# A change to a kernel

A Trainium2 kernel in raw Bass for eight cores. Each change is traced through the code before it is run; then its result is given, and at the end why.

## The inputs

From the reference program:

~~~python
D_MODEL = 1024
BATCH = 8
SEQ = 2048
DEPTH = 4
N_META = 16
MIX_W = D_MODEL
ATT_W = MIX_W // 2
REC_W = MIX_W - ATT_W
ATT_HEAD_DIM = 64
N_ATT_HEADS = ATT_W // ATT_HEAD_DIM
N_REC_BLOCKS = 8
REC_BLOCK = REC_W // N_REC_BLOCKS
CONV_WIDTH = 4
RG_C = 8.0
D_FF = 4 * D_MODEL
Q_BLOCK = 128
NORM_EPS = 1e-6
D_IN = 3 * ATT_W + N_ATT_HEADS + 2 * REC_W
def setup_inputs(seed: int = 0) -> dict:
    key = jax.random.key(seed)
    ks = jax.random.split(key, 24)
    f32 = jnp.float32
    L = DEPTH
    nrm = lambda k, shape, s: (jax.random.normal(k, shape, f32) * s)
    x = jax.random.normal(ks[0], (BATCH, SEQ, D_MODEL), f32)
    meta = nrm(ks[1], (N_META, D_MODEL), 1.0)
    attn_norm_g = 1.0 + nrm(ks[2], (L, D_MODEL), 0.02)
    w_in = nrm(ks[3], (L, D_MODEL, D_IN), D_MODEL ** -0.5)
    b_f = jax.random.uniform(ks[4], (L, N_ATT_HEADS), f32, 1.0, 5.0)
    conv_w = nrm(ks[5], (L, CONV_WIDTH, REC_W), CONV_WIDTH ** -0.5)
    conv_b = nrm(ks[6], (L, REC_W), 0.02)
    w_gate_a = nrm(ks[7], (L, N_REC_BLOCKS, REC_BLOCK, REC_BLOCK), REC_BLOCK ** -0.5)
    b_gate_a = nrm(ks[8], (L, REC_W), 0.02)
    w_gate_x = nrm(ks[9], (L, N_REC_BLOCKS, REC_BLOCK, REC_BLOCK), REC_BLOCK ** -0.5)
    b_gate_x = nrm(ks[10], (L, REC_W), 0.02)
    u = jax.random.uniform(ks[11], (L, REC_W), f32, 0.9, 0.999)
    a_base = u ** (1.0 / RG_C)
    lru_L = jnp.log(a_base) - jnp.log1p(-a_base)
    attn_out_g = 1.0 + nrm(ks[12], (L, ATT_W), 0.02)
    rec_out_g = 1.0 + nrm(ks[13], (L, REC_W), 0.02)
    w_out = nrm(ks[14], (L, MIX_W, D_MODEL), (MIX_W * 2 * DEPTH) ** -0.5)
    mlp_norm_g = 1.0 + nrm(ks[15], (L, D_MODEL), 0.02)
    w_up = nrm(ks[16], (L, D_MODEL, D_FF), D_MODEL ** -0.5)
    w_down = nrm(ks[17], (L, D_FF, D_MODEL), (D_FF * 2 * DEPTH) ** -0.5)
    final_g = 1.0 + nrm(ks[18], (D_MODEL,), 0.02)
    return {"x": x, "meta": meta, "attn_norm_g": attn_norm_g, "w_in": w_in,
            "b_f": b_f, "conv_w": conv_w, "conv_b": conv_b,
            "w_gate_a": w_gate_a, "b_gate_a": b_gate_a,
            "w_gate_x": w_gate_x, "b_gate_x": b_gate_x, "lru_L": lru_L,
            "attn_out_g": attn_out_g, "rec_out_g": rec_out_g, "w_out": w_out,
            "mlp_norm_g": mlp_norm_g, "w_up": w_up, "w_down": w_down,
            "final_g": final_g}
~~~

## The kernel

This version passes the check below. Parts that the changes do not touch are left out, as marked.

~~~python
import numpy as np
import concourse.bass as bass
import concourse.mybir as mybir
from concourse.bass_utils import run_bass_kernel_spmd
F32 = mybir.dt.float32
BF16 = mybir.dt.bfloat16
AF = mybir.ActivationFunctionType
ALU = mybir.AluOpType
DEPTH = 4
T = 2064
S = 2048
D = 1024
# ... lines 13 to 17 left out
TT = [(0, 512), (512, 512), (1024, 512), (1536, 384), (1920, 144)]
BACK = (4, 3, 2, 1, 0)
KT = [(128 * i, 128) for i in range(16)] + [(2048, 16)]
# ... lines 21 to 23 left out
class Count:
    def __init__(self, nc, name, keys, step=1):
        self.sem = nc.alloc_semaphore(name)
        self.step = step
        self.at = {}
# ... lines 29 to 33 left out
    def up(self, key):
        self.done += self.step
        assert self.at[key] == self.done, (key, self.at[key], self.done)
        return self.sem, self.step
# ... lines 38 to 44 left out
    def wait_ge(self, sem, val):
        if self.had.get(sem.name, 0) < val:
            self.had[sem.name] = val
            self.e.wait_ge(sem, val)
# ... lines 49 to 126 left out
def att_order():
    slots, fill, first = [], {}, {}
    for J in BACK:
        first[J] = len(slots)
        keys = [i for i, (k0, _) in enumerate(KT) if k0 < sum(TT[J])]
        if J == 4:
            keys = [tuple(keys[i:i + 2]) for i in range(0, len(keys), 2)]
        else:
            keys = [(i,) for i in keys]
# ... lines 136 to 163 stand in the diff
    if k0 < t0:
        return 0, 0
    return k0 - t0, nk
UNITS = []
# ... lines 168 to 174 left out
UIDX = {k: i for i, k in enumerate(UNITS)}
# ... lines 176 to 178 left out
for _j, (_l, _name, _g, _u) in enumerate(UNITS):
# ... lines 180 to 192 left out
def build():
    nc = bass.Bass("TRN2", target_bir_lowering=False)
    nl = DEPTH
# ... lines 196 to 203 left out
    hsp = nc.dram_tensor("hsp", [5, 128, 4096], F32, kind="Internal").ap()
# ... lines 205 to 209 left out
    HQ = sb("HQ", [128, 8 * T], F32)
    H = [HQ[:, 8 * t0:8 * (t0 + n)].rearrange("p (c t) -> p c t", t=n) for t0, n in TT]
    Q = [HQ[:, 8 * t0:8 * t0 + 4 * n].bitcast(BF16).rearrange("p (h t) -> p h t", t=n) for t0, n in TT]
    K = [HQ[:, 8 * t0 + 4 * n:8 * t0 + 8 * n].bitcast(BF16).rearrange("p (h t) -> p h t", t=n) for t0, n in TT]
    ZT = sb("ZT", [128, 8, T], BF16)
    HID = sb("HID", [128, 8, T], BF16)
    HIDf = HID.rearrange("p c t -> p (c t)")
# ... lines 217 to 235 left out
    PSA = nc.alloc_psum_tensor("ps", [128, 8, 512], F32).ap()
    PS = [PSA[:, i] for i in range(8)]
    off = [0]
    def take(shape, dtype):
        n = int(np.prod(shape[1:]))
        nb = (n * (4 if dtype == F32 else 2) + 31) // 32 * 32
        assert off[0] + nb <= arena_bytes, (off[0], nb, arena_bytes)
        a = ARENA[:, off[0] // 4:(off[0] + nb) // 4]
        off[0] += nb
        if dtype != F32:
            a = a.bitcast(dtype)
        a = a[:, 0:n]
        return a.rearrange("p (a b) -> p a b", b=shape[2]) if len(shape) == 3 else a
    STL = [take([128, 1024], F32) for _ in range(2)]
    off[0] = 0
    RX = take([128, 4, 515], F32)
    RC = take([128, 4, 512], F32)
    RCB = take([128, 4, 512], BF16)
    RSQ = take([128, 4, 512], BF16)
    RRS = take([128, 512], F32)
# ... lines 256 to 262 stand in the diff
    RL = [take([128, 512], F32) for _ in range(4)]
    FSQ = [take([128, 512], BF16) for _ in range(3)]
    FRS = take([128, 512], F32)
    MRf = MR.rearrange("p c t -> p (c t)").bitcast(F32)
    STO = [MRf[:, 1024 * i:1024 * i + 1024] for i in range(2)]
    FY = [MRf[:, 2048 + 1024 * i:3072 + 1024 * i].rearrange("p (c t) -> p c t", t=128) for i in range(2)]
# ... lines 269 to 275 stand in the diff
    FP = [FPa[:, k] for k in range(3)]
    V = HIDf[:, 0:17 * 768].rearrange("p (i c) -> p i c", c=768)
    Vh = HIDf[:, 0:17 * 768].rearrange("p (i a b d) -> p i a b d", a=4, b=3, d=64)
    C = lambda name, keys, step=1: Count(nc, name, keys, step)
    layers = range(nl)
# ... lines 281 to 284 left out
    HSP = [C("s_hsp%d" % j, layers, 16) for j in range(5)]
    HRE = [C("s_hre%d" % j, layers, 16) for j in range(5)]
    FQK = C("s_fqk", layers, 16 * 10)
    FON = C("s_fones", [0], 16 * 8)
    FSP = C("s_fsp", layers, 16 * 2)
    GL = [C("s_gate%d" % i, [l for l in layers if l % 2 == i], 16 * 17) for i in range(2)]
# ... lines 291 to 300 left out
    NIDX = {k: i for i, k in enumerate(norms)}
    NA = C("s_nrm_act", [(m, kc) for m in norms for kc in (range(10) if m[1] == 0 else (8, 9))])
# ... lines 303 to 315 left out
    KVD = C("s_v_dve", [(l, i) for l in layers for i in range(17) if i % 2 == 1])
    KFP = C("s_f_pe", [(l, ti) for l in layers for ti in range(5)])
    KFA = C("s_f_act", [(l, ti) for l in layers for ti in range(6)])
    KFD = C("s_f_dve", [(l, k) for l in layers for k in ("c", "p0", "d0", "p1", "d1", "p2")])
# ... lines 320 to 336 stand in the diff
    KUD = C("s_up_dve", [(l,) + k for l in layers for k in ups])
    UPS = list(UPI)
    dns = [(l, g) + k for l in layers for g in range(4) for k in down_order(l, g)]
    DNI = {k: i for i, k in enumerate(dns)}
# ... lines 341 to 349 left out
        t0, n = TT[ti]
        return [(t0 // 128 + b, t0 + 128 * b, min(128, n - 128 * b)) for b in range((n + 127) // 128)]
    def last_of(unit):
# ... lines 353 to 361 left out
        if name == "up":
            return KUP[l, g, u, 1, 0]
        return KDP[l, g, u, 1, 0 if g < 3 else 4]
    def weights(eng, l, name, g, u):
        j = UIDX[l, name, g, u]
        eng.wait_ge(*WL[WSLOT[j]][j])
        return WB[WSLOT[j]]
    def hready(eng, l, which, kc, t0, n):
# ... lines 370 to 375 left out
        elif which == 1:
            eng.wait_ge(*KPD[l, win_of(t0), kc])
        else:
            eng.wait_ge(*KDD[l - 1, 3, kc // 2, kc % 2, win_of(t0)])
# ... lines 380 to 386 stand in the diff
    def blocks_upto(ti):
        return blocks_of(ti)[-1][0]
    def pool():
        e = Once(nc.gpsimd)
# ... lines 391 to 395 left out
        for a, sg, how in ((neg_bf, -1, ALU.is_gt), (id_f, 1, ALU.is_equal), (id_bf, 1, ALU.is_equal)):
            e.wait_ge(*CONST[10])
            nc.gpsimd.affine_select(out=a, in_=a, pattern=[[sg, 128]], compare_op=how, fill=0.0,
# ... lines 399 to 418 left out
        def load_gates(l):
# ... lines 420 to 423 left out
            sem = GL[i].up(l)[0]
            for q in range(2):
                for dst, srcw in ((GA[i], w_ga), (GX[i], w_gx)):
                    for nn in range(4):
                        nc.gpsimd.dma_start(out=dst[64 * q:64 * q + 64, nn, 64 * q:64 * q + 64],
                                            in_=srcw[l, 2 * nn + q]).then_inc(sem, 16)
            nc.gpsimd.dma_start(out=WF[i], in_=w_in[l, :, 1536:1544].rearrange("(kc p) c -> p kc c", p=128)).then_inc(sem, 16)
        load_gates(0)
        load_units(NWB)
        for l in layers:
# ... lines 434 to 437 left out
            if l + 1 < nl:
# ... lines 439 to 444 left out
            if l + 1 < nl:
                load_units(UIDX[l + 1, "xr", 0, 0] + NWB)
    def sp():
        e = Once(nc.sync)
        def load_params(l):
            i = l % 2
# ... lines 451 to 457 stand in the diff
            for j, (t0, n) in enumerate(TT):
                if l == 0:
                    e.wait_ge(*LA_[blocks_upto(j)])
# ... lines 461 to 463 left out
                nc.sync.dma_start(out=hsp[j, :, 0:8 * n], in_=HQ[:, 8 * t0:8 * (t0 + n)]).then_inc(*HSP[j].up(l))
        def gate_rows(l):
            sem = FQK.up(l)[0]
# ... lines 467 to 472 left out
            nc.sync.dma_start(out=fk[3:6].rearrange("k h t -> h k t"), in_=FPa).then_inc(FSP.sem, 16)
            e.wait_ge(*FSP[l])
            for j, (t0, n) in enumerate(TT):
                e.wait_ge(*HSP[j][l])
# ... lines 477 to 488 stand in the diff
                e.wait_ge(*LT[i - 2, 1])
            nc.sync.dma_start(out=STL[i % 2][0:n, :], in_=hin[t0:t0 + n, :]).then_inc(*HIN[i % 2].up(i))
        e.wait_ge(*CONST.all)
        sem = FON.up(0)[0]
        for dst, src in ((fq[3:6], ones_bf), (fk[0:3], mones_bf)):
            rows = dst.rearrange("k h t -> (k h t)").rearrange("(r c) -> r c", c=128)
            for r0, nr in ((0, 128), (128, 128), (256, 128), (384, 3)):
                nc.sync.dma_start(out=rows[r0:r0 + nr], in_=src[0:nr, :]).then_inc(sem, 16)
# ... lines 497 to 503 stand in the diff
        for b, (t0, n) in enumerate(KT):
            e.wait_ge(*KS0[b])
            e.wait_ge(*KS1[b])
# ... lines 507 to 512 left out
    def pe():
        e = Once(nc.tensor)
        mm_ = nc.tensor.matmul
        e.wait_ge(*CONST.all)
        def norm(m):
            l, which, j = m
            n = TT[j][1]
            ps = PS[norm_bank(m)]
            if which == 0 and l > 0 and j < 2:
                e.wait_ge(*KUA[UPS[160 * l - 1]])
            elif which == 0 and j >= 2:
                e.wait_ge(*NA[(l, which, j - 2), 8])
            for kc in range(8):
                if which == 0:
                    e.wait_ge(*NA[m, kc])
# ... lines 528 to 531 left out
        def zready(l, which, t0, n):
            e.wait_ge(*ND[(l, which, win_of(t0 + n - 1)), 7])
        for i, (t0, n) in enumerate(KT):
# ... lines 535 to 548 left out
        for l in layers:
            par = l % 2
            def xy(step, n, c):
# ... lines 552 to 555 left out
                if k < 2 and l == 0:
                    e.wait_ge(*NA[(0, 0, 4 - k), 8])
# ... lines 558 to 567 left out
            def gate(n, c):
# ... lines 569 to 581 left out
                else:
                    e.wait_ge(*KUA[UPS[160 * l - 1]])
# ... lines 584 to 594 left out
            def fill(it):
# ... lines 596 to 610 left out
                else:
                    _, w_, u, mm, ti = it
# ... lines 613 to 616 left out
                    x.then_inc(*KQP.up((l, w_, u, mm, ti)))
# ... lines 618 to 667 left out
            def scores(t):
                _, J, p, keys = ITEMS[t]
                ps2 = PSA[:, 2 * (t % 2):2 * (t % 2) + 2]
                n = TT[J][1]
                for z, i in enumerate(keys):
                    k0, nk = KT[i]
                    q0, nd = att_cols(J, i)
                    w = win_of(k0)
                    k0 -= TT[w][0]
                    for ab in range(2):
                        h = 2 * p + ab
                        ps = ps2[0:nk, z, ab * n:ab * n + n] if J == 4 else ps2[0:nk, ab, 0:n]
                        x = mm_(ps[:, q0:n], lhsT=K[w][0:70, h, k0:k0 + nk], rhs=Q[J][0:70, h, q0:n], start=True, stop=(nd == 0))
                        if nd > 0:
                            x = mm_(ps[:, q0:q0 + nd], lhsT=id_bf[:, 0:nk], rhs=neg_bf[:, 0:nd], start=False, stop=True)
                x.then_inc(*KSP.up((l, t)))
            def attnorm(t):
                J = ITEMS[t][1]
                n = TT[J][1]
                e.wait_ge(*KOD[l, GRP.index((J, 3)), 1])
                for c in range(4):
                    x = mm_(PS[2 * (t % 2)][:, 0:n], lhsT=ones_bf, rhs=ASQ[:, c, 0:n], start=(c == 0), stop=(c == 3))
                x.then_inc(*KSP.up((l, t)))
            def values(t):
                _, J, p, keys = ITEMS[t]
# ... lines 693 to 726 stand in the diff
                elif t >= 2 and ITEMS[t - 2][0] == "n":
                    e.wait_ge(*KNA[l, ITEMS[t - 2][1]])
                if ITEMS[t][0] == "s":
                    scores(t)
                elif ITEMS[t][0] == "n":
                    attnorm(t)
                if t >= 2 and ITEMS[t - 2][0] == "s":
# ... lines 734 to 759 stand in the diff
                    w = weights(e, l, "dn", g, u)
                    e.wait_ge(*KUD[l, g, 3, 1, ti])
                    if k - 160 * l < 4:
                        e.wait_ge(*NA[(l, 1, 0), 8])
                    else:
                        e.wait_ge(*KDD[dns[k - 4]])
                    for kc in range(8):
# ... lines 767 to 773 stand in the diff
    def pe_finish(e, ti):
        t0, n = TT[ti]
        for kc in range(8):
# ... lines 777 to 779 left out
            elif kc == 0:
                e.wait_ge(*KUA[UPS[-1]])
            nc.tensor.matmul(PS[3][:, 0:n], lhsT=ones_bf, rhs=FSQ[(8 * ti + kc) % 3][:, 0:n], start=(kc == 0), stop=(kc == 7)).then_inc(
                *KSS.up((ti, kc)))
        for b, tb, nb in blocks_of(ti):
            for g in range(2):
                q = 2 * b + g
                p3 = PS[q % 3].rearrange("p (a b) -> p a b", b=128)
# ... lines 788 to 796 left out
    def act():
        e = Once(nc.scalar)
        act_ = nc.scalar.activation
        e.wait_ge(*CONST.all)
        def norm(m):
            l, which, j = m
            t0, n = TT[j]
            for kc in range(8):
# ... lines 805 to 807 left out
                act_(out=NSQ[:, kc, 0:n], in_=H[j][:, kc, :], func=AF.Square).then_inc(*NA.up((m, kc)))
            normexp(m)
        def normexp(m):
            l, which, j = m
            n = TT[j][1]
            e.wait_ge(*NP[m])
            if NIDX[m] > 0:
                e.wait_ge(*ND[norms[NIDX[m] - 1], 7])
            act_(out=NRS[:, 0:n], in_=PS[norm_bank(m)][:, 0:n], func=AF.Ln, bias=EPSB, scale=1.0 / D).then_inc(*NA.up((m, 8)))
            e.wait_ge(*NA[m, 8])
            act_(out=NRS[:, 0:n], in_=NRS[:, 0:n], func=AF.Exp, scale=-0.5).then_inc(*NA.up((m, 9)))
        for i, (t0, n) in enumerate(KT):
# ... lines 820 to 822 left out
            act_(out=H[w][:, 0:4, t0 - TT[w][0]:t0 - TT[w][0] + n], in_=ps3[:, :, 0:n], func=AF.Copy).then_inc(*LA_.up(i))
# ... lines 824 to 826 left out
        for l in layers:
            par = l % 2
            PP = PPt[par]
# ... lines 830 to 832 left out
            act_(out=SM[:, 16:20], in_=PP[:, 28:32], func=AF.Exp, scale=-1.0).then_inc(*KRA.up((l, "sp1")))
            e.wait_ge(*KRA[l, "sp1"])
            act_(out=SM[:, 16:20], in_=SM[:, 16:20], func=AF.Ln, bias=1.0).then_inc(*KRA.up((l, "sp2")))
            def xcopy(n, c):
# ... lines 837 to 842 left out
                else:
                    e.wait_ge(*KUD[UPS[160 * l - 1]])
                act_(out=RX[:, c, 3:3 + N], in_=PS[4 + XY.index(("xr", n, c)) % 2][:, 0:N], func=AF.Copy).then_inc(*KRA.up((l, "x", n, c)))
            def evict(it):
                t0, n = TT[it[-1]]
                ps = PS[6 + FILLS.index(it) % 2]
                if it[0] == "f":
                    e.wait_ge(*KFP[l, it[1]])
                    e.wait_ge(*KRD[l, "sm2", -1])
                    for j in range(2):
                        e.wait_ge(*HSP[j][l])
# ... lines 854 to 858 left out
                else:
                    _, w_, u, mm, ti = it
# ... lines 861 to 864 left out
                    act_(out=dst[0:64, 4 * u + 2 * mm, :], in_=ps[0:64, 0:n], func=AF.Copy).then_inc(*KQA.up((l, w_, u, mm, ti)))
                    act_(out=dst[0:64, 4 * u + 2 * mm + 1, :], in_=ps[64:128, 0:n], func=AF.Copy).then_inc(*KQB.up((l, w_, u, mm, ti)))
            def sqr(n):
# ... lines 868 to 871 left out
                act_(out=RSQ[:, :, 0:N], in_=RG[:, :, 0:N], func=AF.Square).then_inc(*KRA.up((l, "sqr", n)))
            def recnorm(n):
# ... lines 874 to 877 left out
                act_(out=RRS[:, 0:N], in_=PS[0][:, 0:N], func=AF.Ln, bias=EPSB, scale=1.0 / 512).then_inc(*KRA.up((l, "n1", n)))
                e.wait_ge(*KRA[l, "n1", n])
                act_(out=RRS[:, 0:N], in_=RRS[:, 0:N], func=AF.Exp, scale=-0.5).then_inc(*KRA.up((l, "n2", n)))
            def gelu(n, c):
# ... lines 882 to 886 left out
                act_(out=RG[:, c, 0:N], in_=PS[4 + XY.index(("yr", n, c)) % 2][:, 0:N], func=AF.Gelu_apprx_tanh).then_inc(*KRA.up((l, "gelu", n, c)))
# ... lines 888 to 893 left out
            for n in range(5):
                N = TT[n][1]
                for c in range(4):
# ... lines 897 to 903 left out
                    act_(out=RA[:, c, 0:N], in_=PS[b][:, 0:N], func=AF.Tanh, bias=SM[:, 8 + c:9 + c], scale=0.5).then_inc(*KRA.up((l, "r", n, c)))
                    act_(out=RI[:, c, 0:N], in_=PS[b + 1][:, 0:N], func=AF.Tanh, bias=SM[:, 12 + c:13 + c], scale=0.5).then_inc(
                        *KRA.up((l, "i", n, c)))
                for c in range(4):
                    e.wait_ge(*KRA[l, "r", n, c])
                    act_(out=RA[:, c, 0:N], in_=RA[:, c, 0:N], func=AF.Exp, bias=SM[:, c:c + 1], scale=SM[:, c:c + 1]).then_inc(
# ... lines 910 to 914 left out
                act_(out=RM[:, :, 0:N], in_=RA[:, :, 0:N], func=AF.Square).then_inc(*KRA.up((l, "aa", n)))
                evict(FILL[n + 1][1])
                e.wait_ge(*KRA[l, "aa", n])
                act_(out=RM[:, :, 0:N], in_=RM[:, :, 0:N], func=AF.Ln, bias=QRT, scale=-0.25).then_inc(*KRA.up((l, "ln", n)))
                evict(FILL[n + 1][2])
                e.wait_ge(*KRA[l, "ln", n])
                act_(out=RM[:, :, 0:N], in_=RM[:, :, 0:N], func=AF.Exp, scale=0.5).then_inc(*KRA.up((l, "mult", n)))
                if n >= 1:
                    sqr(n - 1)
                for it in FILL[n + 1][3:5]:
                    evict(it)
                if n >= 1:
                    recnorm(n - 1)
                for it in FILL[n + 1][5:]:
                    evict(it)
# ... lines 930 to 935 left out
            for i, (t0, nk) in enumerate(KT):
                if i % 2 == 0:
                    if i == 4:
                        recnorm(4)
                    if i == 16:
                        e.wait_ge(*KRD[l, "mr", 4, 3])
# ... lines 942 to 947 stand in the diff
                n = TT[J][1]
                ps2 = PSA[:, 2 * (t % 2):2 * (t % 2) + 2]
                if kind == "s":
                    nk = KT[keys[0]][1]
                    q0, nd = att_cols(J, keys[-1])
                    e.wait_ge(*KSP[l, t])
                    if t >= 4 and ITEMS[t - 4][0] == "s":
                        e.wait_ge(*KOP[l, t - 4])
                    elif t >= 5:
                        e.wait_ge(*KOP[l, t - 5])
                    if J < 4:
                        src, dst = ps2[0:nk, :, q0:n], PT[t % 4][0:nk, :, q0:n]
                    elif len(keys) == 2:
                        src, dst = ps2[0:nk, :, 0:2 * n], PT[t % 4][0:nk, :, 0:2 * n]
                    else:
                        src = ps2[0:nk, 0, 0:2 * n].rearrange("p (a q) -> p a q", a=2)[:, :, q0:n]
                        dst = PT[t % 4][0:nk, 0, 0:2 * n].rearrange("p (a q) -> p a q", a=2)[:, :, q0:n]
                    act_(out=dst, in_=src, func=AF.Exp, scale=0.125).then_inc(*KEA.up((l, t)))
# ... lines 966 to 995 stand in the diff
                    continue
                for kc in range(8):
                    k = 8 * ti + kc
# ... lines 999 to 1001 left out
                    act_(out=FSQ[k % 3][:, 0:n], in_=H[ti][:, kc, :], func=AF.Square).then_inc(*KSA.up((ti, kc)))
# ... lines 1003 to 1005 left out
                act_(out=FRS[:, 0:n], in_=PS[3][:, 0:n], func=AF.Ln, bias=EPSB, scale=1.0 / D).then_inc(*KSA.up((ti, 8)))
                e.wait_ge(*KSA[ti, 8])
                act_(out=FRS[:, 0:n], in_=FRS[:, 0:n], func=AF.Exp, scale=-0.5).then_inc(*KSA.up((ti, 9)))
                for b, tb, nb in blocks_of(ti):
                    e.wait_ge(*KST[b, 0])
                    if b >= 2:
                        e.wait_ge(*OUT[b % 2][b - 2])
                    act_(out=STO[b % 2][0:nb, 0:512], in_=PS[(2 * b) % 3][0:nb, :], func=AF.Copy).then_inc(*KS0.up(b))
    def dve():
# ... lines 1015 to 1027 stand in the diff
        for i, (t0, n) in enumerate(KT):
            ps3 = PS[(2 * i + 1) % 4].rearrange("p (a b) -> p a b", b=128)
            e.wait_ge(*LT[i, 1])
            w = win_of(t0)
            v.tensor_copy(out=H[w][:, 4:8, t0 - TT[w][0]:t0 - TT[w][0] + n], in_=ps3[:, :, 0:n]).then_inc(*LD_.up(i))
            for j in range(5):
                if i == blocks_upto(j):
                    normmul((0, 0, j))
        for l in layers:
            par = l % 2
            PP = PPt[par]
            e.wait_ge(*KRA[l, "sp2"])
            v.tensor_scalar(out=SM[:, 0:4], in0=SM[:, 16:20], scalar1=-4.0, scalar2=None, op0=ALU.mult).then_inc(*KRD.up((l, "sm0", -1)))
            v.tensor_scalar(out=SM[:, 8:16], in0=PP[:, 20:28], scalar1=0.5, scalar2=None, op0=ALU.mult).then_inc(*KRD.up((l, "sm1", -1)))
            if l > 0:
                e.wait_ge(*KFA[l - 1, 4])
            v.tensor_scalar(out=SM[0:8, 20:21], in0=PP[0:8, 64:65], scalar1=-1.0, scalar2=None, op0=ALU.mult).then_inc(*KRD.up((l, "sm2", -1)))
            v.memset(RX[:, :, 0:3], 0.0).then_inc(*KRD.up((l, "halo", -1)))
            def conv(n, c):
# ... lines 1047 to 1051 left out
                v.tensor_scalar(out=RC[:, c, 0:N], in0=RX[:, c, 3:3 + N], scalar1=PP[:, c * 4 + 3:c * 4 + 4],
                                scalar2=PP[:, 16 + c:17 + c], op0=ALU.mult, op1=ALU.add).then_inc(*KRD.up((l, "c0", n, c)))
                for kk in (2, 1, 0):
                    e.wait_ge(*KRD[l, "c%d" % (2 - kk), n, c])
                    v.scalar_tensor_tensor(out=RC[:, c, 0:N], in0=RX[:, c, kk:kk + N], scalar=PP[:, c * 4 + kk:c * 4 + kk + 1],
                                           in1=RC[:, c, 0:N], op0=ALU.mult, op1=ALU.add).then_inc(*KRD.up((l, "c%d" % (3 - kk), n, c)))
# ... lines 1058 to 1065 left out
            def recout(n):
                t0, N = TT[n]
                e.wait_ge(*KRA[l, "n2", n])
                for c in range(4):
                    v.scalar_tensor_tensor(out=MR[:, c, t0:t0 + N], in0=RG[:, c, 0:N], scalar=PP[:, 32 + c:33 + c],
                                           in1=RRS[:, 0:N], op0=ALU.mult, op1=ALU.mult).then_inc(*KRD.up((l, "mr", n, c)))
# ... lines 1072 to 1074 left out
            for n in range(6):
                for c in range(4):
                    if n >= 1:
                        N = TT[n - 1][1]
                        e.wait_ge(*KRA[l, "gelu", n - 1, c])
                        v.tensor_tensor(out=RG[:, c, 0:N], in0=RG[:, c, 0:N], in1=RM[:, c, 0:N], op=ALU.mult).then_inc(*KRD.up((l, "rec", n - 1, c)))
                    if n < 5:
                        N = TT[n][1]
                        e.wait_ge(*KRA[l, "i", n, c])
                        v.scalar_tensor_tensor(out=RI[:, c, 0:N], in0=RI[:, c, 0:N], scalar=1.0, in1=RC[:, c, 0:N],
                                               op0=ALU.add, op1=ALU.mult).then_inc(*KRD.up((l, "u1", n, c)))
# ... lines 1086 to 1089 left out
                if n < 5:
                    N = TT[n][1]
                    for c in range(4):
                        e.wait_ge(*KRA[l, "mult", n])
                        e.wait_ge(*KRD[l, "u1", n, c])
                        v.tensor_tensor(out=RI[:, c, 0:N], in0=RI[:, c, 0:N], in1=RM[:, c, 0:N], op=ALU.mult).then_inc(*KRD.up((l, "u2", n, c)))
# ... lines 1096 to 1098 left out
                        v.tensor_tensor_scan(out=RM[:, c, 0:N], data0=RA[:, c, 0:N], data1=RI[:, c, 0:N],
                                             initial=0.0 if n == 0 else HL[:, c:c + 1], op0=ALU.mult, op1=ALU.add).then_inc(
# ... lines 1101 to 1103 left out
                if n == 4:
                    e.wait_ge(*KFA[l, 5])
                    v.tensor_tensor_scan(out=FC, data0=FL, data1=FL, initial=0.0, op0=ALU.add, op1=ALU.max).then_inc(*KFD.up((l, "c")))
                    e.wait_ge(*KFD[l, "c"])
                    v.tensor_scalar(out=FP[0], in0=FC, scalar1=8.0, scalar2=None, op0=ALU.mult).then_inc(*KFD.up((l, "p0")))
                    e.wait_ge(*KFD[l, "p0"])
                    v.scalar_tensor_tensor(out=FL, in0=FC, scalar=8.0, in1=FP[0], op0=ALU.mult, op1=ALU.subtract).then_inc(*KFD.up((l, "d0")))
# ... lines 1111 to 1115 left out
                    v.tensor_copy(out=FP[2], in_=FC).then_inc(*KFD.up((l, "p2")))
                if 1 <= n < 5:
                    recout(n - 1)
            def outadd(J, m):
# ... lines 1120 to 1126 stand in the diff
                v.tensor_tensor(out=NSQ[:, m, 0:n], in0=H[J][:, m, :], in1=H[J][:, m, :], op=ALU.mult).then_inc(*NQ.up(((l, 1, J), m)))
            for i, (t0, nk) in enumerate(KT):
                if i == 5:
                    recout(4)
                if i % 2 == 1:
# ... lines 1132 to 1186 stand in the diff
                    e.wait_ge(*KDP[l, g, u, mm, ti])
                    if g > 0:
# ... lines 1189 to 1198 stand in the diff
                                e.wait_ge(*KST[b - 2, 1])
                            for kc in range(8):
                                x = v.scalar_tensor_tensor(out=FY[b % 2][:, kc, 0:nb], in0=H[ti][:, kc, tb - t0:tb - t0 + nb],
                                                           scalar=PP[:, 52 + kc:53 + kc], in1=FRS[:, tb - t0:tb - t0 + nb],
                                                           op0=ALU.mult, op1=ALU.mult)
# ... lines 1204 to 1207 left out
                            v.tensor_copy(out=STO[b % 2][0:nb, 512:1024], in_=PS[(2 * b + 1) % 3][0:nb, :]).then_inc(*KS1.up(b))
# ... lines 1209 to 1227 left out
    for kc in range(8):
# ... lines 1229 to 1250 left out
~~~

## The check

Each version is built for the chip and then run in the instruction-level simulator with its race detector on. The run must end, and the outputs must be finite and agree with the reference within bounds. A version can fail by a data race, a semaphore race, a deadlock, NaN or inf, wrong values, a read of memory that it has not written, or a refusal by the build. The simulator fills memory that was never written with NaN and refuses most reads of bytes that still belong to an earlier tile.

## Change 1, to the kernel above

~~~diff
--- before.py
+++ after.py
@@ -136,28 +136,32 @@
         for p in range(4):
             slots += [("s", J, p, k) for k in keys]
         if J < 4:
-            slots.insert(first[J] + 8, ("n", J + 1, 0, ()))
+            slots.insert(first[J] + 10, ("n", J + 1, 0, ()))
     end = len(slots)
-    slots += [("gap", 0, 0, ())] * 5 + [("n", 0, 0, ())] + [("gap", 0, 0, ())] * 16
-    for J, a, d, z in ((4, first[3] + 12, 5, first[3] + 56), (3, first[2] + 12, 4, first[2] + 46), (2, first[1] + 11, 2, first[1] + 31)):
+    for J, a, d, z in ((4, first[3] + 14, 5, first[3] + 55), (3, first[2] + 14, 4, first[2] + 46), (2, first[1] + 14, 2, first[1] + 31)):
         for m in range(8):
             fill[a + d * m] = ("out", J, m)
         fill[z] = ("n2", J)
-    at = [first[0] + 12, first[0] + 14, end, end + 1, end + 2, end + 3, end + 6, end + 7]
-    for m in range(8):
-        fill[at[m]] = ("out", 1, m)
-    at = [end + 8, end + 10, end + 11, end + 12, end + 13, end + 14, end + 15, end + 16]
-    for m in range(8):
-        fill[at[m]] = ("out", 0, m)
-    fill[end + 9] = ("n2", 1)
+    up = [("up",) + k for k in UPS0]
+    tail = [("out", 1, m) for m in range(8)] + up[0:3] + [("n2", 1)] + up[3:6] + [("out", 0, m) for m in range(8)]
+    tail += up[6:10] + [("n2", 0)] + up[10:16]
+    for i, it in enumerate(tail):
+        fill[end + i] = it
+        slots.append(("n", 0, 0, ()) if i == 7 else ("gap", 0, 0, ()))
+    slots.append(("gap", 0, 0, ()))
     return slots, fill
+UPS0 = [(0, 0, mm, ti) for mm in range(2) for ti in (4, 3, 2)] + [(0, 0, mm, 1) for mm in range(2)]
+UPS0 += [(0, 1, mm, ti) for mm in range(2) for ti in (4, 3, 2, 1)]
 ITEMS, OFILL = att_order()
-OFILLS = [OFILL[t] for t in sorted(OFILL)] + [("n2", 0)]
+OFILLS = [OFILL[t] for t in sorted(OFILL) if OFILL[t][0] != "up"]
+OBANK = [7 if it[1] > 1 else (7, 5)[k % 2] for k, it in enumerate(OFILLS)]
+OPREV = [max([i for i in range(k) if OBANK[i] == OBANK[k]], default=None) for k in range(len(OFILLS))]
 NIT = len(ITEMS)
 LASTK = [max(i for i in range(17) if KT[i][0] < a + n) for a, n in TT]
 GRP = [(J, p) for J in BACK for p in range(4)]
 GEND = {t: GRP.index(it[1:3]) for t, it in enumerate(ITEMS) if it[0] == "s" and it[3][-1] == LASTK[it[1]]}
-SLAST = {J: max(t for t, it in enumerate(ITEMS) if it[0] == "s" and it[1] == J) for J in BACK}
+SLAST = {max(t for t, it in enumerate(ITEMS) if it[0] == "s" and it[1] == J): J for J in BACK}
+ABANK = [((4, 5), (6, 4), (5, 6))[g % 3] for g in range(20)]
 def att_cols(J, i):
     k0, nk = KT[i]
     t0, n = TT[J]
@@ -256,7 +260,7 @@
     off[0] = 0
     PT = [take([128, 2, 512], BF16) for _ in range(4)]
     OT = take([128, 5, 512], F32)
-    ARS = take([128, 512], F32)
+    ASQ = take([128, 4, 512], BF16)
     off[0] = arena_bytes - 8192
     NSQ = take([128, 8, 512], BF16)
     off[0] = 0
@@ -269,7 +273,8 @@
     RG4 = [HIDf[:, 8 * T - 4096 * (4 - i):8 * T - 4096 * (3 - i)].bitcast(F32).rearrange("p (c t) -> p c t", t=512) for i in range(4)]
     RA, RI, RM, RG = RG4
     LN = [HIDf[:, 17 * 768 + 1024 * i:17 * 768 + 1024 * i + 1024].bitcast(F32) for i in range(2)]
-    ASQ = ZT[:, 4:8, 0:512]
+    ARS = HIDf[:, 17 * 768 + 2048:17 * 768 + 3072].bitcast(F32)
+    RAW = [[ZT[:, 4 + 2 * i + ab, 0:1024].bitcast(F32) for ab in range(2)] for i in range(2)]
     FL = HQ[96:104, 0:T]
     FC = HQ[96:104, T:2 * T]
     FPa = HQ[96:104, 2 * T:2 * T + 3 * T // 2].bitcast(BF16).rearrange("p (k t) -> p k t", t=T)
@@ -320,17 +325,19 @@
     KSP = C("s_att_s", [(l, t) for l in layers for t in range(NIT) if ITEMS[t][0] != "gap"])
     KEA = C("s_att_exp", [(l, t) for l in layers for t in range(NIT) if ITEMS[t][0] == "s"])
     KOP = C("s_att_o", [(l, t) for l in layers for t in range(NIT) if ITEMS[t][0] == "s"])
-    KEV = C("s_att_ev", [(l, g, k) for l in layers for g in range(20) for k in range(4)])
+    KOA = C("s_att_oa", [(l, g) for l in layers for g in range(20)])
+    KEV = C("s_att_ev", [(l, g, k) for l in layers for g in range(20) for k in range(2)])
+    KLS = [C("s_att_sum%d" % i, [(l, g) for l in layers for g in range(20) if g % 2 == i], 32) for i in range(2)]
     KLA = C("s_att_ln", [(l, g, s) for l in layers for g in range(20) for s in range(2)])
     KOD = C("s_att_od", [(l, g, s) for l in layers for g in range(20) for s in range(2)])
     KNA = C("s_att_nln", [(l, J) for l in layers for J in BACK])
     KNB = C("s_att_nexp", [(l, J) for l in layers for J in BACK])
-    KND = C("s_att_nd", [(l, J) for l in layers for J in BACK])
+    KND = C("s_att_nd", [(l, J, c) for l in layers for J in BACK for c in (1, 3)])
     om = [(ti, m) for ti in BACK for m in range(8)]
     KPP = C("s_out_pe", [(l,) + k for l in layers for k in om])
     KPD = C("s_out_dve", [(l,) + k for l in layers for k in om])
     ups = [(g, u, mm, ti) for g in range(4) for u in range(4) for mm in range(2) for ti in BACK]
-    ups[0:10] = [(0, 0, mm, ti) for mm in range(2) for ti in (4, 3, 2, 1)] + [(0, 0, mm, 0) for mm in range(2)]
+    ups[0:40] = UPS0 + [(0, u, mm, 0) for u in range(2) for mm in range(2)] + [k for k in ups if k[0] == 0 and k[1] >= 2]
     UPI = {(l,) + k: i + 160 * l for l in layers for i, k in enumerate(ups)}
     KUP = C("s_up_pe", [(l,) + k for l in layers for k in ups])
     KUA = C("s_up_act", [(l,) + k for l in layers for k in ups])
@@ -380,7 +387,7 @@
     def norm_bank(m):
         l, which, j = m
         if which == 1:
-            return 6 + OFILLS.index(("n2", j)) % 2
+            return OBANK[OFILLS.index(("n2", j))]
         if which == 0 and l > 0:
             return j % 2
         return 4 + j % 2
@@ -451,7 +458,7 @@
             if l >= 2:
                 e.wait_ge(*KRD[l - 2, "mr", 4, 3])
                 e.wait_ge(*KFA[l - 2, 4])
-                e.wait_ge(*KND[l - 2, 0])
+                e.wait_ge(*KND[l - 2, 0, 3])
                 e.wait_ge(*ND[(l - 2, 1, 0), 7])
             nc.sync.dma_start(out=PPt[i], in_=ppd[l]).then_inc(*PPL[i].up(l))
         def spill(l):
@@ -477,12 +484,16 @@
                 e.wait_ge(*ND[(l, 0, j), 7])
                 nc.sync.dma_start(out=Q[j][64:70], in_=fq[:, :, t0:t0 + n]).then_inc(sem, 16)
                 nc.sync.dma_start(out=K[j][64:70], in_=fk[:, :, t0:t0 + n]).then_inc(sem, 16)
-        def reload(l):
-            for j in BACK:
-                t0, n = TT[j]
-                e.wait_ge(*HSP[j][l])
-                e.wait_ge(*KSP[l, SLAST[j]])
-                nc.sync.dma_start(out=HQ[:, 8 * t0:8 * (t0 + n)], in_=hsp[j, :, 0:8 * n]).then_inc(*HRE[j].up(l))
+        def shift(l, g):
+            n = TT[GRP[g][0]][1]
+            sem = KLS[g % 2].up((l, g))[0]
+            e.wait_ge(*KEV[l, g, 1])
+            if g >= 2:
+                e.wait_ge(*KOD[l, g - 2, 0])
+            elif l > 0:
+                e.wait_ge(*KOD[l - 1, 18 + g, 0])
+            nc.sync.dma_start(out=LN[g % 2][0:64, 0:n], in_=RAW[g % 2][0][64:128, 0:n]).then_inc(sem, 16)
+            nc.sync.dma_start(out=LN[g % 2][64:128, 0:n], in_=RAW[g % 2][1][0:64, 0:n]).then_inc(sem, 16)
         load_params(0)
         for i, (t0, n) in enumerate(KT):
             if i >= 2:
@@ -497,7 +508,8 @@
         for l in layers:
             spill(l)
             gate_rows(l)
-            reload(l)
+            for g in range(20):
+                shift(l, g)
             if l + 1 < nl:
                 e.wait_ge(*KPD[l, 0, 7])
                 load_params(l + 1)
@@ -693,34 +705,53 @@
                 n = TT[J][1]
                 g = GRP.index((J, p))
                 e.wait_ge(*KEA[l, t])
-                if keys[0] == 0 and g >= 1:
-                    e.wait_ge(*KEV[l, g - 1, 3])
                 for z, i in enumerate(keys):
                     nk = KT[i][1]
                     q0, _ = att_cols(J, i)
                     for ab in range(2):
+                        if i == 0 and g >= 2 - ab:
+                            e.wait_ge(*KEV[l, g - 2 + ab, 1 - ab])
                         pt = PT[t % 4][0:nk, z, ab * n:ab * n + n] if J == 4 else PT[t % 4][0:nk, ab, 0:n]
-                        x = mm_(PS[4 + ab][:, q0:n], lhsT=V[0:nk, i, 192 * p + 64 * ab:192 * p + 64 * ab + 128],
+                        x = mm_(PS[ABANK[g][ab]][:, q0:n], lhsT=V[0:nk, i, 192 * p + 64 * ab:192 * p + 64 * ab + 128],
                                 rhs=pt[:, q0:n], start=(i == 0), stop=(i == LASTK[J]))
+                        if ab == 0 and i == LASTK[J]:
+                            x.then_inc(*KOA.up((l, g)))
                 x.then_inc(*KOP.up((l, t)))
+            def obank(q):
+                p = OPREV[q]
+                if p is None and OBANK[q] == 5:
+                    e.wait_ge(*KEV[l, 18, 1])
+                elif p is not None and OFILLS[p][0] == "out":
+                    e.wait_ge(*KPD[(l,) + OFILLS[p][1:]])
+                elif p is not None:
+                    e.wait_ge(*NA[(l, 1, OFILLS[p][1]), 8])
             def outproj(J, m):
                 t0, n = TT[J]
                 q = OFILLS.index(("out", J, m))
                 w = weights(e, l, "o", 0, m // 2)
-                e.wait_ge(*KND[l, J])
-                if q >= 2 and OFILLS[q - 2][0] == "out":
-                    e.wait_ge(*KPD[(l,) + OFILLS[q - 2][1:]])
-                elif q >= 2:
-                    e.wait_ge(*NA[(l, 1, OFILLS[q - 2][1]), 8])
+                e.wait_ge(*KND[l, J, 3])
+                obank(q)
                 for kc in range(8):
                     rhs = ZT[:, kc, t0:t0 + n] if kc < 4 else MR[:, kc - 4, t0:t0 + n]
-                    x = mm_(PS[6 + q % 2][:, 0:n], lhsT=w[:, kc, (m % 2) * 128:(m % 2) * 128 + 128], rhs=rhs,
+                    x = mm_(PS[OBANK[q]][:, 0:n], lhsT=w[:, kc, (m % 2) * 128:(m % 2) * 128 + 128], rhs=rhs,
                             start=(kc == 0), stop=(kc == 7))
                 x.then_inc(*KPP.up((l, J, m)))
             def n2(J):
-                q = OFILLS.index(("n2", J))
-                e.wait_ge(*KPD[(l,) + OFILLS[q - 2][1:]])
+                obank(OFILLS.index(("n2", J)))
                 norm((l, 1, J))
+            def up(g, u, mm, ti):
+                t0, n = TT[ti]
+                k = UPI[l, g, u, mm, ti]
+                w = weights(e, l, "up", g, u)
+                zready(l, 1, t0, n)
+                if k - 160 * l < 4:
+                    e.wait_ge(*KNA[l, 0])
+                else:
+                    e.wait_ge(*KUA[UPS[k - 4]])
+                for kc in range(8):
+                    x = mm_(PS[k % 4][:, 0:n], lhsT=w[:, kc, mm * 128:mm * 128 + 128], rhs=ZT[:, kc, t0:t0 + n],
+                            start=(kc == 0), stop=(kc == 7))
+                x.then_inc(*KUP.up((l, g, u, mm, ti)))
             for t in range(NIT):
                 if t >= 2 and ITEMS[t - 2][0] == "s":
                     e.wait_ge(*KEA[l, t - 2])
@@ -734,26 +765,14 @@
                     values(t - 2)
                 if t in OFILL and OFILL[t][0] == "out":
                     outproj(*OFILL[t][1:])
+                elif t in OFILL and OFILL[t][0] == "n2":
+                    n2(OFILL[t][1])
                 elif t in OFILL:
-                    n2(OFILL[t][1])
+                    up(*OFILL[t][1:])
             for g in range(4):
-                for (g_, u, mm, ti) in ups:
-                    if g_ != g:
-                        continue
-                    t0, n = TT[ti]
-                    k = UPI[l, g, u, mm, ti]
-                    w = weights(e, l, "up", g, u)
-                    zready(l, 1, t0, n)
-                    if k - 160 * l == 2:
-                        n2(0)
-                    if k - 160 * l < 4:
-                        e.wait_ge(*KNA[l, 0])
-                    else:
-                        e.wait_ge(*KUA[UPS[k - 4]])
-                    for kc in range(8):
-                        x = mm_(PS[k % 4][:, 0:n], lhsT=w[:, kc, mm * 128:mm * 128 + 128], rhs=ZT[:, kc, t0:t0 + n],
-                                start=(kc == 0), stop=(kc == 7))
-                    x.then_inc(*KUP.up((l, g, u, mm, ti)))
+                for k in ups:
+                    if k[0] == g and k not in UPS0:
+                        up(*k)
                 for (u, mm, ti) in down_order(l, g):
                     t0, n = TT[ti]
                     k = DNI[l, g, u, mm, ti]
@@ -767,7 +786,7 @@
                         x = mm_(PS[4 + k % 4][:, 0:n], lhsT=w[:, kc, mm * 128:mm * 128 + 128], rhs=HID[:, kc, t0:t0 + n],
                                 start=(kc == 0), stop=(kc == 7))
                     x.then_inc(*KDP.up((l, g, u, mm, ti)))
-                    if l + 1 < nl and g == 3 and ti > 0 and (u, mm) == (1, 1):
+                    if l + 1 < nl and g == 3 and ti > 0 and (u, mm) == ((0, 1) if ti < 4 else (1, 1)):
                         norm((l + 1, 0, ti - 1))
                     if l + 1 == nl and g == 3 and (u, mm) == (3, 1):
                         pe_finish(e, ti)
@@ -942,6 +961,15 @@
                     e.wait_ge(*KVP[l, i])
                     act_(out=Vh[0:nk, i, :, 0:3:2, :], in_=PS[4 + i % 4][0:nk, :].rearrange("p (a b d) -> p a b d", a=4, b=2),
                          func=AF.Copy).then_inc(*KVA.up((l, i)))
+            def relu(g, u, mm, ti):
+                n = TT[ti][1]
+                k = UPI[l, g, u, mm, ti]
+                e.wait_ge(*KUP[l, g, u, mm, ti])
+                if k - 160 * l < 4:
+                    e.wait_ge(*KOP[l, max(GEND)])
+                if k >= 4:
+                    e.wait_ge(*KUD[UPS[k - 4]])
+                act_(out=RL[k % 4][:, 0:n], in_=PS[k % 4][:, 0:n], func=AF.Relu).then_inc(*KUA.up((l, g, u, mm, ti)))
             e.wait_ge(*KRD[l, "mr", 4, 3])
             for t in range(NIT):
                 kind, J, p, keys = ITEMS[t]
@@ -966,30 +994,28 @@
                 elif kind == "n":
                     e.wait_ge(*KSP[l, t])
                     if J < 4:
-                        e.wait_ge(*KND[l, J + 1])
+                        e.wait_ge(*KND[l, J + 1, 3])
                     act_(out=ARS[:, 0:n], in_=ps2[:, 0, 0:n], func=AF.Ln, bias=EPSB, scale=1.0 / 512).then_inc(*KNA.up((l, J)))
                     e.wait_ge(*KNA[l, J])
                     act_(out=ARS[:, 0:n], in_=ARS[:, 0:n], func=AF.Exp, scale=-0.5).then_inc(*KNB.up((l, J)))
-                if t - 4 in GEND:
-                    g = GEND[t - 4]
+                if t in SLAST:
+                    e.wait_ge(*HSP[J][l])
+                    nc.scalar.dma_start(out=HQ[:, 8 * TT[J][0]:8 * sum(TT[J])], in_=hsp[J, :, 0:8 * n]).then_inc(*HRE[J].up(l))
+                if t - 1 in OFILL and OFILL[t - 1][0] == "up":
+                    relu(*OFILL[t - 1][1:])
+                if t - 6 in GEND:
+                    g = GEND[t - 6]
                     n = TT[GRP[g][0]][1]
                     ln = LN[g % 2][:, 0:n]
-                    e.wait_ge(*KEV[l, g, 3])
+                    e.wait_ge(*KLS[g % 2][l, g])
                     act_(out=ln, in_=ln, func=AF.Ln).then_inc(*KLA.up((l, g, 0)))
                     e.wait_ge(*KLA[l, g, 0])
                     act_(out=ln, in_=ln, func=AF.Exp, scale=-1.0).then_inc(*KLA.up((l, g, 1)))
                 if t - 1 in OFILL and OFILL[t - 1][0] == "n2":
                     normexp((l, 1, OFILL[t - 1][1]))
-            e.wait_ge(*KND[l, 0])
-            for (g, u, mm, ti) in ups:
-                n = TT[ti][1]
-                k = UPI[l, g, u, mm, ti]
-                if k - 160 * l == 2:
-                    normexp((l, 1, 0))
-                e.wait_ge(*KUP[l, g, u, mm, ti])
-                if k >= 4:
-                    e.wait_ge(*KUD[UPS[k - 4]])
-                act_(out=RL[k % 4][:, 0:n], in_=PS[k % 4][:, 0:n], func=AF.Relu).then_inc(*KUA.up((l, g, u, mm, ti)))
+            for k in ups:
+                if k not in UPS0:
+                    relu(*k)
             for ti, (t0, n) in enumerate(TT):
                 if l + 1 < nl:
                     norm((l + 1, 0, ti))
@@ -1015,13 +1041,13 @@
         e = Once(nc.vector)
         v = nc.vector
         e.wait_ge(*CONST.all)
-        def normmul(m):
+        def normmul(m, kcs=range(8)):
             l, which, j = m
             t0, n = TT[j]
             gcol = 36 if which == 0 else 44
             e.wait_ge(*PPL[l % 2][l])
             e.wait_ge(*NA[m, 9])
-            for kc in range(8):
+            for kc in kcs:
                 hready(e, l, which, kc, t0, n)
                 v.scalar_tensor_tensor(out=ZT[:, kc, t0:t0 + n], in0=H[j][:, kc, :], scalar=PPt[l % 2][:, gcol + kc:gcol + kc + 1],
                                        in1=NRS[:, 0:n], op0=ALU.mult, op1=ALU.mult).then_inc(*ND.up((m, kc)))
@@ -1120,7 +1146,7 @@
                 n = TT[J][1]
                 e.wait_ge(*HRE[J][l])
                 e.wait_ge(*KPP[l, J, m])
-                v.tensor_tensor(out=H[J][:, m, :], in0=PS[6 + OFILLS.index(("out", J, m)) % 2][:, 0:n], in1=H[J][:, m, :], op=ALU.add).then_inc(
+                v.tensor_tensor(out=H[J][:, m, :], in0=PS[OBANK[OFILLS.index(("out", J, m))]][:, 0:n], in1=H[J][:, m, :], op=ALU.add).then_inc(
                     *KPD.up((l, J, m)))
                 e.wait_ge(*KPD[l, J, m])
                 e.wait_ge(*NP[norms[NIDX[l, 1, J] - 1]])
@@ -1132,55 +1158,57 @@
                     e.wait_ge(*KVP[l, i])
                     v.tensor_copy(out=Vh[0:nk, i, :, 0:3:2, :], in_=PS[4 + i % 4][0:nk, :].rearrange("p (a b d) -> p a b d", a=4, b=2)).then_inc(
                         *KVD.up((l, i)))
-            for t in range(NIT):
-                if ITEMS[t][0] == "n":
-                    J = ITEMS[t][1]
-                    t0, n = TT[J]
-                    e.wait_ge(*KNB[l, J])
-                    for c in range(4):
-                        x = v.scalar_tensor_tensor(out=ZT[:, c, t0:t0 + n], in0=OT[:, GRP.index((J, c)) % 5, 0:n], scalar=PP[:, 60 + c:61 + c],
-                                                   in1=ARS[:, 0:n], op0=ALU.mult, op1=ALU.mult)
-                    x.then_inc(*KND.up((l, J)))
+            def attmul(J, cs):
+                t0, n = TT[J]
+                e.wait_ge(*KNB[l, J])
+                for c in cs:
+                    x = v.scalar_tensor_tensor(out=ZT[:, c, t0:t0 + n], in0=OT[:, GRP.index((J, c)) % 5, 0:n], scalar=PP[:, 60 + c:61 + c],
+                                               in1=ARS[:, 0:n], op0=ALU.mult, op1=ALU.mult)
+                x.then_inc(*KND.up((l, J, cs[-1])))
+            def relu2(g, u, mm, ti):
+                t0, n = TT[ti]
+                r = RL[UPI[l, g, u, mm, ti] % 4][:, 0:n]
+                e.wait_ge(*KUA[l, g, u, mm, ti])
+                v.tensor_tensor(out=HID[:, 2 * u + mm, t0:t0 + n], in0=r, in1=r, op=ALU.mult).then_inc(*KUD.up((l, g, u, mm, ti)))
+            for t in range(NIT + 1):
                 if t - 2 in GEND:
                     g = GEND[t - 2]
+                    n = TT[GRP[g][0]][1]
+                    e.wait_ge(*KOA[l, g])
+                    if g >= 2:
+                        e.wait_ge(*KOD[l, g - 2, 0])
+                    v.tensor_copy(out=RAW[g % 2][0][:, 0:n], in_=PS[ABANK[g][0]][:, 0:n]).then_inc(*KEV.up((l, g, 0)))
+                    e.wait_ge(*KOP[l, t - 2])
+                    v.tensor_copy(out=RAW[g % 2][1][:, 0:n], in_=PS[ABANK[g][1]][:, 0:n]).then_inc(*KEV.up((l, g, 1)))
+                if t - 1 in OFILL and OFILL[t - 1][0] == "out":
+                    outadd(*OFILL[t - 1][1:])
+                elif t - 1 in OFILL and OFILL[t - 1][0] == "up":
+                    relu2(*OFILL[t - 1][1:])
+                for d in (2, 3):
+                    if 0 <= t - d < NIT and ITEMS[t - d][0] == "n":
+                        attmul(ITEMS[t - d][1], (2 * d - 4, 2 * d - 3))
+                if t - 8 in GEND:
+                    g = GEND[t - 8]
                     J, p = GRP[g]
                     n = TT[J][1]
-                    ln, ot = LN[g % 2], OT[:, g % 5]
-                    e.wait_ge(*KOP[l, t - 2])
+                    raw, ln, ot = RAW[g % 2], LN[g % 2], OT[:, g % 5]
+                    e.wait_ge(*KEV[l, g, 1])
+                    e.wait_ge(*KLA[l, g, 1])
                     if g >= 5:
-                        e.wait_ge(*KND[l, GRP[g - 5][0]])
-                    if g >= 2:
-                        e.wait_ge(*KOD[l, g - 2, 0])
-                    v.tensor_copy(out=ln[0:64, 0:n], in_=PS[4][64:128, 0:n]).then_inc(*KEV.up((l, g, 0)))
-                    v.tensor_copy(out=ln[64:128, 0:n], in_=PS[5][0:64, 0:n]).then_inc(*KEV.up((l, g, 1)))
-                    v.tensor_copy(out=ot[0:64, 0:n], in_=PS[4][0:64, 0:n]).then_inc(*KEV.up((l, g, 2)))
-                    v.tensor_copy(out=ot[64:128, 0:n], in_=PS[5][64:128, 0:n]).then_inc(*KEV.up((l, g, 3)))
-                if t - 5 in GEND:
-                    g = GEND[t - 5]
-                    J, p = GRP[g]
-                    n = TT[J][1]
-                    ln, ot = LN[g % 2], OT[:, g % 5]
-                    e.wait_ge(*KLA[l, g, 1])
-                    v.tensor_tensor(out=ot[:, 0:n], in0=ot[:, 0:n], in1=ln[:, 0:n], op=ALU.mult).then_inc(*KOD.up((l, g, 0)))
+                        e.wait_ge(*KND[l, GRP[g - 5][0], 3])
+                    v.tensor_tensor(out=ot[0:64, 0:n], in0=raw[0][0:64, 0:n], in1=ln[0:64, 0:n], op=ALU.mult)
+                    v.tensor_tensor(out=ot[64:128, 0:n], in0=raw[1][64:128, 0:n], in1=ln[64:128, 0:n], op=ALU.mult).then_inc(*KOD.up((l, g, 0)))
                     e.wait_ge(*KOD[l, g, 0])
                     if J < 4:
                         e.wait_ge(*KSP[l, ITEMS.index(("n", J + 1, 0, ()))])
                     v.tensor_tensor(out=ASQ[:, p, 0:n], in0=ot[:, 0:n], in1=ot[:, 0:n], op=ALU.mult).then_inc(*KOD.up((l, g, 1)))
-                if t - 1 in OFILL and OFILL[t - 1][0] == "out":
-                    outadd(*OFILL[t - 1][1:])
-                if t - 3 in OFILL and OFILL[t - 3][0] == "n2":
-                    normmul((l, 1, OFILL[t - 3][1]))
+                for d in (3, 4, 5, 6):
+                    if t - d in OFILL and OFILL[t - d][0] == "n2":
+                        normmul((l, 1, OFILL[t - d][1]), (2 * d - 6, 2 * d - 5))
             for g in range(4):
-                for (g_, u, mm, ti) in ups:
-                    if g_ != g:
-                        continue
-                    t0, n = TT[ti]
-                    r = RL[UPI[l, g, u, mm, ti] % 4]
-                    if UPI[l, g, u, mm, ti] - 160 * l == 2:
-                        normmul((l, 1, 0))
-                    e.wait_ge(*KUA[l, g, u, mm, ti])
-                    v.tensor_tensor(out=HID[:, 2 * u + mm, t0:t0 + n], in0=r[:, 0:n], in1=r[:, 0:n], op=ALU.mult).then_inc(
-                        *KUD.up((l, g, u, mm, ti)))
+                for k in ups:
+                    if k[0] == g and k not in UPS0:
+                        relu2(*k)
                 for (u, mm, ti) in down_order(l, g):
                     t0, n = TT[ti]
                     m = 2 * u + mm
@@ -1189,10 +1217,12 @@
                         e.wait_ge(*KDD[l, g - 1, u, mm, ti])
                     v.tensor_tensor(out=H[ti][:, m, :], in0=PS[4 + DNI[l, g, u, mm, ti] % 4][:, 0:n], in1=H[ti][:, m, :],
                                     op=ALU.add).then_inc(*KDD.up((l, g, u, mm, ti)))
-                    if g == 3 and m == 7:
-                        if l + 1 < nl:
-                            normmul((l + 1, 0, ti))
-                            continue
+                    if g == 3 and l + 1 < nl and 1 <= ti <= 3 and 3 <= m <= 6:
+                        normmul((l + 1, 0, ti - 1), (2 * m - 6, 2 * m - 5))
+                    if g == 3 and l + 1 < nl and ti == 4 and m == 7:
+                        normmul((l + 1, 0, 3))
+                        normmul((l + 1, 0, 4))
+                    if g == 3 and l + 1 == nl and m == 7:
                         for b, tb, nb in blocks_of(ti):
                             e.wait_ge(*KSA[ti, 9])
                             if b >= 2:
~~~

### Trace

1. Hunks in order.
- att_order: "n" moves to `first[J] + 10`, fills shift, a tail of 34 fills interleaves `up` items; new `UPS0`, `OBANK`, `OPREV`, `ABANK`; `SLAST` is inverted.
- Arena: `ASQ` takes the place of `ARS`; `ARS` moves to HIDf; `RAW` lies in ZT rows 4 to 7.
- Semaphores: `KOA`, `KLS[2]` are new, `KEV` has 2 keys per group, `KND` gains c; `ups[0:40]` is reordered.
- norm_bank uses `OBANK`; load_params waits on `KND[..., 3]`.
- SP: `reload` goes, `shift` comes (two DMAs per group, RAW to LN).
- PE: values over `ABANK`, `obank`, `up` in slots, an earlier next-layer `norm`.
- ACT: `relu`, the reload DMA, Ln/Exp of LN at slot +6.
- DVE: `attmul`, `relu2`, evict to RAW, `normmul` in pieces, next-layer `normmul` moved.

2. Slot arithmetic. J=0 has 4 keys × 4 pairs plus one "n" at +10, so `end = first[0] + 17`. The tail is 8 + 3 + 1 + 3 + 8 + 4 + 1 + 6 = 34 entries, plus a closing gap: NIT = end+35. Index 7 carries ("n",0). The n2(1) sits at end+11, out0 at end+15..22, n2(0) at end+27, the last up at end+33. ACT treats that up at end+34; DVE reaches end+33 for the last n2(0) piece. Nothing falls off the loops.

3. Do `ups` and the issue order agree? UPS0 has 6+2+8 = 16 keys, then 4 with ti=0, then 20 with u≥2: 40. The tail issues up[0:16] in order, and the later loops skip UPS0. KUP, KUA and KUD rise in key order. `last_of` returns `KUP[l, g, u, 1, 0]`; for u=0 and u=1 that remains the last use.

4. Value banks. `ABANK` is (4,5),(6,4),(5,6). g=1: bank 4 was g=0's ab 0, wait KEV[0,0]. g=2: bank 5 was g=0's ab 1, wait KEV[0,1]; bank 6 was g=1's ab 0, wait KEV[1,0]. g=3: bank 4 was g=1's ab 1, wait KEV[1,1]. These are exactly `KEV[l, g - 2 + ab, 1 - ab]`. DVE copies the first bank after KOA while PE may still write the second, a different bank. g=1's first use of bank 6 follows V blocks 2, 6, 10, 14, which ACT evicts before any exp; the `KEA` wait covers it.

5. Fill banks. Items 0..26 use bank 7 alone, each waiting for the previous one's KPD or NA. out(1,0) is k=27, bank 5; then 7, 5, and so on. g=18 has (4,5), g=19 has (6,4). So bank 5 is free after `KEV[l, 18, 1]`, the wait in `obank`. n2(1) is k=35, bank 5, after k=33; out(0,1) is k=37, bank 5, after NA of n2(1); n2(0) is k=44, bank 7. The down loop waits on `NA[(l, 1, 0), 8]`, which follows all out0 additions and all KEV. No collision.

6. RAW and LN lifetime. DVE writes RAW[g%2] after KOD[g-2,0]. SP waits KEV[g,1] and KOD[g-2,0] and issues two DMAs; KLS steps by 32, both must land. ACT waits KLS, then DVE waits KLA. g+2's DMA cannot start before KOD[g,0], so the two increments of one parity never mix with the next. Rows: ab 0 puts sums in 64:128, sent to LN[0:64]; ab 1 puts sums in 0:64, sent to LN[64:128]. The multiplies then start in the same quadrant on both inputs.

7. RAW in ZT. Columns 0:1024 of rows 4..7 are windows 0 and 1. Out-projections read only ZT rows kc<4. n2(1) writes them from DVE at end+14, after group 19's multiply at end+7 and DVE's own wait on `KOD[l, g, 0]`; SP's reads are before KLS. The first RAW write waits KOA, a PE instruction after the projections that read ZT.

8. ARS and LN in HID. LN spans 13056..15104, ARS 15104..16128, the end is 16512; both lie under RG (12416..16512). ACT waits `KRD[l, "mr", 4, 3]` before its item loop, and LN's DMA waits KEV, after recout(4). V ends at 13056. Tail `relu2` writes HID rows 0..3 (0..8256), overlapping V: the first four relus wait `KOP[l, max(GEND)]`, after the last V read. Rows 6 and 7 come only after the item loop. RL shares bytes with PT; the same KOP wait covers it.

9. ASQ in the arena. PT 8192 + OT 10240 = 18432, ASQ ends at 22528; NSQ starts at arena_bytes − 8192. Overlap would need arena_bytes < 30720. The size is on a left-out line, so no fault can be read from it; the moving of ARS out is consistent with a place for exactly ASQ. Under RCB and RSQ (16448..24640) the recurrent reads precede the first ASQ write through recout(4).

10. Does the OT ring turn safely? g=17 needs OT slot 2, held by g=12 (J=1). Its multiply is at DVE first[0]+15 and waits KND[1,3], issued at first[0]+13 on the same engine. The other groups have more room. KEV[g] needs KOD[g-2,0]: at four slots per group, GEND(g)+2 is at least GEND(g-2)+10, later than +8. No self-wait.

11. Cycle test across PE, DVE, ACT. attnorm at first[J]+10 needs DVE's first[J]+7, which needs ACT's first[J]+5. outproj at +14 needs DVE's +13, which needs ACT's +10. g=16's ASQ write at DVE first[0]+11 needs PE slot 10. At end+7 attnorm(0) needs DVE end+7, whose outadd needs PE end+6. up[0] at end+8 waits KNA[l,0] from ACT end+7. up[6] at end+23 needs ND of window 1, at DVE end+17. Every arrow points backwards.

12. up(0,0) is used at end+8 while the four "o" units are still live, the last of them until end+22; five slots must coexist. NWB and slot assignment are left out. up(0,1) first appears after out0. Nothing printed shows a shortage.

13. Reload from the ACT queue. At t in SLAST, ACT has waited KSP[l,t]; keys of window J are read only by query windows ≥ J, all issued earlier since BACK descends. HSP is waited. Engine writes of Q/K by ACT are ordered through the scores that read them. A DMA issued from ACT is HWDGE, as the Trainium skill's DMA page says, so the issuing engine is legal. HRE is then waited by outadd.

14. Next-layer norms. PE issues norm(ti-1) at m=1 for ti 1..3; DVE multiplies at m=3..6 with kc 0..7 in pairs. ACT's Ln for norm j waits ND[j-1,7], done at ti=j, m=6; DVE needs norm j at ti=j+1. At ti=4, m=7 DVE does window 3, then 4, and KDD m=7 is already raised for window 4's squares. No ring of waits, given that down_order for g=3 runs ti upwards, as `last_of` with ti=4 suggests; the order itself is left out.

15. Weighing. No fault follows from the printed lines. The riskiest new access is RAW/LN through SP, closed by the full 32 on `KLS` and `KOD[l, g - 2, 0]`. The residue is unseen: arena size against ASQ/NSQ (a race if too small) and weight slots (a deadlock if too few). The forecast is a pass.

Verdict before the run: it passes the check (chance of passing: 80 in 100).

### Result

The version passed the check. It also gave the right result on a Trainium2 chip.

## Why change 1 passed

A near version failed with a semaphore race:

~~~text
SemaphoreRace: SP (I-640) increments semaphore 153:s_att_sum from 512 to 528 and is not ordered after Activation (I-25756)'s wait for it >= 512, which can be met by SP (I-636) (incremented it to 496), SP (I-637) (incremented it to 512) and also by SP (I-637) (incremented it to 512) and this update: on hardware the wait may pass after either.
~~~

From that version to this one:

~~~diff
--- before.py
+++ after.py
@@ -148,5 +148,5 @@
     for i, it in enumerate(tail):
         fill[end + i] = it
-        slots.append(("n", 0, 0, ()) if i == 6 else ("gap", 0, 0, ()))
+        slots.append(("n", 0, 0, ()) if i == 7 else ("gap", 0, 0, ()))
     slots.append(("gap", 0, 0, ()))
     return slots, fill
@@ -328,5 +328,5 @@
     KOA = C("s_att_oa", [(l, g) for l in layers for g in range(20)])
     KEV = C("s_att_ev", [(l, g, k) for l in layers for g in range(20) for k in range(2)])
-    KLS = C("s_att_sum", [(l, g) for l in layers for g in range(20)], 32)
+    KLS = [C("s_att_sum%d" % i, [(l, g) for l in layers for g in range(20) if g % 2 == i], 32) for i in range(2)]
     KLA = C("s_att_ln", [(l, g, s) for l in layers for g in range(20) for s in range(2)])
     KOD = C("s_att_od", [(l, g, s) for l in layers for g in range(20) for s in range(2)])
@@ -487,5 +487,5 @@
         def shift(l, g):
             n = TT[GRP[g][0]][1]
-            sem = KLS.up((l, g))[0]
+            sem = KLS[g % 2].up((l, g))[0]
             e.wait_ge(*KEV[l, g, 1])
             if g >= 2:
@@ -1008,5 +1008,5 @@
                     n = TT[GRP[g][0]][1]
                     ln = LN[g % 2][:, 0:n]
-                    e.wait_ge(*KLS[l, g])
+                    e.wait_ge(*KLS[g % 2][l, g])
                     act_(out=ln, in_=ln, func=AF.Ln).then_inc(*KLA.up((l, g, 0)))
                     e.wait_ge(*KLA[l, g, 0])
~~~

The near version's race lies in the new `shift` path. Per group, SP issues two DMAs from `RAW` into `LN`, and ACT then reads `LN` after a wait on `KLS`.

In the near version one `s_att_sum` served every group at 32 each. The message's wait for 512 is 16 × 32, so likely group 15. SP's I-637 brings 512, and I-640, which makes 528, is likely group 16's first DMA. SP issues that after `KEV[l, g, 1]` and `KOD[l, g - 2, 0]`, that is, group 14's multiply. Neither follows ACT's wait for group 15 or the increments which that wait counts, so group 16's increment can stand in for one of group 15's. The rule is the message's. The Trainium skill's DMA page says the same of two DMAs in flight sharing one semaphore: the wait can pass before the earlier data has landed.

Here `sem = KLS[g % 2].up((l, g))[0]` gives each parity its own semaphore. Group 17 is the next on group 15's, and its DMAs wait `KOD[l, g - 2, 0]`. DVE raises that after `KLA[l, g, 1]`, which ACT raises after `e.wait_ge(*KLS[g % 2][l, g])`. Across layers, `KOD[l - 1, 18 + g, 0]` keeps the parity. Every later increment is thus ordered behind the wait, and 32 per group means both DMAs landed.

The diff's other line, `if i == 7`, does not touch `s_att_sum` and plays no part in the message. Read from the code, it removes a second fault. With `i == 6`, PE at end+6 would wait in `attnorm` for group 19's `KOD`, which DVE raises at end+7 only after the `outadd` of the projection that PE issues behind that same `attnorm`.

The trace in hindsight. The forecast was right. Step 6 decided it: "g+2's DMA cannot start before KOD[g,0]", so one parity's increments stay apart; the near version's race confirms that this was a real risk. Step 11 checked the other line that differs: "At end+7 attnorm(0) needs DVE end+7, whose outadd needs PE end+6" holds only with the "n" item at end+7.

Step 7 is false in "n2(1) writes them from DVE at end+14". The pieces at end+14 and end+15 write rows 0 to 3; RAW's rows 4 to 7 are written at end+16 and end+17. The order after group 19's multiply at end+7 still holds.

Steps 9, 12 and 14 rested on left-out lines: arena size, weight slots, `down_order`. The pass settles that this build shows no fault from them in the simulator, and the chip run gave the right result.

To carry over. When DMAs of successive groups raise one semaphore, check that each later group's DMA is ordered behind the consumer's wait for the earlier one, or behind the increments which that wait counts. With a semaphore per buffer slot, the wait that frees the slot before the next DMA can supply that order.
